# A change to a kernel

A Trainium2 kernel in raw Bass for eight cores. Each change is traced through the code before it is run; then its result is given, and at the end why.

## The inputs

From the reference program:

~~~python
D_MODEL = 1024
BATCH = 1
SEQ = 2048
DEPTH = 1
CONV_WIDTH = D_MODEL
CONV_K = 3
MLA_HEADS = 8
QK_NOPE = 128
QK_ROPE = 64
V_HEAD = 128
Q_LORA = 384
KV_LORA = 256
MLA_WIDTH = MLA_HEADS * V_HEAD
ROPE_THETA = 10000.0
Q_BLOCK = 128
EPS = 1e-6
_SEGMENTS = [CONV_WIDTH, CONV_WIDTH, CONV_WIDTH, CONV_WIDTH,
             Q_LORA, KV_LORA, QK_ROPE, MLA_WIDTH,
             D_MODEL, D_MODEL]
N_IN = int(sum(_SEGMENTS))
SPLIT_POINTS = [int(v) for v in np.cumsum(_SEGMENTS)[:-1]]
kernel_name = "hybrid_conv_mla_gated_merge"
_drawn_inputs = setup_inputs
def setup_inputs(seed: int = 0) -> dict:
    key = jax.random.key(seed)
    ks = jax.random.split(key, 20)
    f32 = jnp.float32
    def w(k, shape, fan_in):
        return jax.random.normal(k, shape, f32) * (fan_in ** -0.5)
    def gain(k, shape):
        return 1.0 + 0.01 * jax.random.normal(k, shape, f32)
    x = jax.random.normal(ks[0], (BATCH, SEQ, D_MODEL), f32)
    c = jax.random.normal(ks[1], (BATCH, D_MODEL), f32)
    positions = jnp.broadcast_to(jnp.arange(SEQ, dtype=jnp.int32)[None, :], (BATCH, SEQ))
    return {
        "x": x,
        "c": c,
        "positions": positions,
        "w_ada": w(ks[2], (DEPTH, D_MODEL, 3 * D_MODEL), D_MODEL) * 0.1,
        "b_ada": 0.01 * jax.random.normal(ks[3], (DEPTH, 3 * D_MODEL), f32),
        "g_pre": gain(ks[4], (DEPTH, D_MODEL)),
        "w_in": w(ks[5], (DEPTH, D_MODEL, N_IN), D_MODEL),
        "conv_w": w(ks[6], (DEPTH, CONV_K, CONV_WIDTH), CONV_K),
        "w_conv_out": w(ks[7], (DEPTH, CONV_WIDTH, D_MODEL), CONV_WIDTH),
        "g_q": gain(ks[8], (DEPTH, Q_LORA)),
        "w_uq": w(ks[9], (DEPTH, Q_LORA, MLA_HEADS * (QK_NOPE + QK_ROPE)), Q_LORA),
        "g_kv": gain(ks[10], (DEPTH, KV_LORA)),
        "w_ukv": w(ks[11], (DEPTH, KV_LORA, MLA_HEADS * (QK_NOPE + V_HEAD)), KV_LORA),
        "w_mla_out": w(ks[12], (DEPTH, MLA_WIDTH, D_MODEL), MLA_WIDTH),
        "w_out": w(ks[13], (DEPTH, D_MODEL, D_MODEL), D_MODEL),
        "g_post": gain(ks[14], (DEPTH, D_MODEL)),
    }
def setup_inputs(seed=0):
    import zlib
    import numpy as np
    out = dict(_drawn_inputs(seed))
    spreads = {}
    factors = {'b_ada': 5.474,
     'g_pre': 8.0,
     'g_q': 22.993,
     'w_uq': 6.15,
     'g_kv': 24.445,
     'w_ukv': 3.416,
     'w_mla_out': 3.444,
     'g_post': 64.0}
    for name, (base, spread) in spreads.items():
        noise = np.random.default_rng([zlib.crc32(name.encode()), seed]).standard_normal(out[name].shape)
        drawn = base * np.exp(spread * noise) if base else spread * noise
        out[name] = __import__('jax').numpy.asarray(drawn.astype(out[name].dtype))
    for name, factor in factors.items():
        out[name] = (out[name] * factor).astype(out[name].dtype)
    return out
~~~

## The kernel

This version passes the check below. Parts that the changes do not touch are left out, as marked.

~~~python
from contextlib import ExitStack
import numpy as np
import concourse.bass as bass
from concourse import mybir
CORES = 8
P = 128
SEQ, D = 2048, 1024
KD = D // P
SB = SEQ // P
RUN = P // CORES
OWN = SB * RUN
TB = OWN // P
CONV_K = 3
PAD = CONV_K - 1
HALO = SB * PAD
EXT = OWN + HALO
EXT_AT = [*range(0, EXT - P, P), EXT - P]
HEADS, NOPE, ROPE, VD = 8, 128, 64, 128
HALF = ROPE // 2
Q_LORA, KV_LORA = 384, 256
KQ, KL = Q_LORA // P, KV_LORA // P
KVW = KV_LORA + ROPE
EPS = 1e-6
ROPE_THETA = 10000.0
SCALE = float((NOPE + ROPE) ** -0.5)
MASKED = -3.0e38
CH = 512
# ... lines 28 to 31 left out
ACT = mybir.ActivationFunctionType
ALU = mybir.AluOpType
AX = mybir.AxisListType
C_BADA = 0
C_GPRE = C_BADA + 3 * KD
C_GQ = C_GPRE + KD
C_CONV = C_GQ + KQ
C_GPOST = C_CONV + CONV_K * KD
C_ROW = C_GPOST + KD
N_CST = C_ROW + 1
ROUND = 12582912.0
def _parts(x, bits, n):
    out = []
    for _ in range(n - 1):
        e = np.floor(np.log2(x))
        step = 2.0 ** (e - bits + 1)
        p = np.floor(x / step) * step
        out.append(float(p))
        x = x - p
    return out + [float(np.float32(x))]
TWO_PI = _parts(2.0 * np.pi, 8, 5)
TURN_STEPS = 2 + 2 * len(TWO_PI)
TAB_STEPS = 2 + 2 * TURN_STEPS + 1
TABLE = SB + TB
RAW = 4
RING, RING_F = 3, 5
RING_START = 6
START = RING + RING_START
AHEAD = 2
UNITS = []
TILES = []
FIRST = KQ + 4
H_GROUPS = [(0, 2), (2, 3), (3, 4), (4, 5), (5, 6), (6, 7), (7, 8)]
H_POOL = 7
BY_POOL = (2, 4)
START_LOW = {3: 0, 6: 1, 7: 2, 10: 3, 11: 4, 12: 5, 14: 6}
START_ROOT = 1
R_AT = 128
ADA_RAW = 7
START_LOADS = [("ada", 0), ("ada", 1), ("ada", 2), ("ada", 3), ("w1", 0), ("ada", 4), ("ada", 5), ("w1", 1), ("ada", 6),
               ("ada", 7), ("w1", 2), ("ada", 8), ("ada", 9), ("w1", 3), ("ada", 10), ("ada", 11), ("w1", 4), ("w1", 5),
               ("ada", 12), ("ada", 13), ("w1", 6), ("ada", 14), ("ada", 15), ("w1", 7), ("w1", 8)]
START_PRODUCTS = [(n, k) for n in range(3) for k in range(4)] + [(n, 4) for n in range(3)] + [(3, k) for k in range(5)] \
    + [(n, 5) for n in range(4)] + [(4, k) for k in range(6)] + [(5, k) for k in range(6)] + [(n, 6) for n in range(6)] \
    + [(6, k) for k in range(7)] + [(n, 7) for n in range(FIRST)]
EXTRA = {}
W_TILES = []
def _unit(kind, i, tile=None):
    if tile is not None and tile not in W_TILES:
        W_TILES.append(tile)
        TILES.append(tile)
    UNITS.append((kind, i, W_TILES.index(tile) if tile is not None else None))
def _plan():
# ... lines 85 to 88 left out
    for i in range(KD):
        for kind in "vcbz":
            _unit(kind, i, ("w1", w1))
            w1 += 1
            if (kind, i) == ("c", 1):
                _unit("qss", 0)
            if kind == "z" and i >= 1:
                TILES.append(("stat", 2 * (i - 1)))
                TILES.append(("stat", 2 * (i - 1) + 1))
    for kind in ("ga", "ya", "zz", "gb"):
        for j in range(KD):
            _unit(kind, j, ("w1", w1))
            w1 += 1
            if kind == "ga":
                TILES.append(("gate", j))
            if kind == "ya" and j < 2:
                TILES.append(("stat", SB - 2 + j))
            if kind == "ya" and j in (5, 6):
                _unit("gg", j - 5)
            if kind == "ga" and j in (1, 4, 7):
                _unit("kvb", j // 3)
    def keys(g):
        for a in (KL, *range(KL)):
            _unit("kt", (g, a))
    def queries(kind, half):
        for tb in range(TB):
            _unit(kind, (tb, half), ("qr", half) if kind == "qr" else None)
    for b in range(SB):
        _unit("kv", b, ("xt", b))
        if 4 <= b < SB - 1:
            EXTRA[len(UNITS) - 1] = [(b // 4 - 1, b % 4)]
        if b in (7, 11, 15):
            keys((b - 7) // 4)
        if b in (3, 7, 11, 15):
            for h in (b // 2 - 1, b // 2):
                _unit("q", h, ("uq", h // 2))
        if b in (6, 9):
            queries("qr", b // 8)
# ... lines 127 to 137 left out
KW_BEHIND = [("w1", 20 + 4 * part) for part in range(KL + 1)]
LAST_GATE = [t for t in W_TILES if t[0] == "w1"][-1]
W_FINAL = len(W_TILES)
# ... lines 141 to 143 left out
UNIT_AT = {(kind, i): n for n, (kind, i, _) in enumerate(UNITS)}
TILE_AT = {t: s for s, t in enumerate(TILES)}
W_AT = {t: j for j, t in enumerate(W_TILES)}
LAST_USE = {}
# ... lines 148 to 150 left out
N_UNITS = len(UNITS)
DEEP = 2 * RAW
DEEP_FROM, DEEP_TO = START + RAW, TILE_AT[("w1", KQ + 5 * KD)]
RAW_PLACE, RAW_TURN, RAW_BEFORE = [], [], []
# ... lines 155 to 163 left out
ROTARY = {}
# ... lines 165 to 167 left out
def tile_width(t):
    kind = t[0]
    if kind in ("uq", "qr"):
        return 2 * Q_LORA
    return 1024
def latent_columns(i):
    n = ROPE if i == KL else P
    return slice(i * P, i * P + n), slice(i * D, i * D + KD * n), n
OL_PAIRS = [[], [0], [1], [2, 3]]
OL_EARLY = SB - 2
F_EARLY = 2
A_UNITS = [[0, 1, 2, 3], [4, 5], [6, 7]] + [[b] for b in range(8, SB)]
EXP_AHEAD = 2
CHUNKS, GROUPS = [], []
# ... lines 182 to 191 left out
CHUNK_N, BANK_USE = {}, {}
# ... lines 193 to 198 left out
SCORE_USES = list(_uses)
SEGMENTS = {}
BLOCK_END = {}
# ... lines 202 to 207 left out
GROUP_N = {}
# ... lines 209 to 211 left out
GROUP_END = [max(s for (u, i, _), s in SEGMENTS.items() if GROUP_N[u, i] == n) for n in range(len(GROUP_N))]
# ... lines 213 to 233 left out
STEPS = attention_steps()
TURNS = {s[0:1] + s[1:]: n for n, s in enumerate(x for x in STEPS if x[0] in ("turn", "out"))}
P_LAST = {}
# ... lines 237 to 239 left out
def build(nc, xo, xtok, pos, cst, crow, gkv, invf, hmask, wada, xall, xt, w1, kvw, uq, qr, uk, uv, mo, wo, out):
    with ExitStack() as ctx:
        sem = lambda name: ctx.enter_context(nc.semaphore(name))
        sems = lambda name, n: [sem(f"{name}{i}") for i in range(n)]
        psum = ctx.enter_context(nc.psum_tensor("psum", [P, 8, CH], F32))
        base = (nc.sbuf_base + 63) // 64 * 64
        def at(name, kib, shape, dt=F32):
            return nc.alloc_sbuf_tensor_at(name, [P] + list(shape), dt, offset=base + int(kib * 1024))
        ones = at("ones", 0, [P])
        ident = at("ident", 0.5, [P])
        ident_b = at("ident_b", 1, [P], BF16)
        mask_b = at("mask_b", 1.25, [P], BF16)
        consts = at("consts", 1.5, [N_CST])
        ada = at("ada", 1.8125, [3 * KD])
        a_col = at("a_col", 1.90625, [KD])
        g_col = at("g_col", 1.9375, [KD])
        scale_b = at("scale_b", 2.78125, [KD])
        x_ss = at("x_ss", 1.96875, [SB])
        r_tok = at("r_tok", 2.03125, [SB])
        st_t = at("st_t", 2.09375, [3, SB])
        kv_ss = at("kv_ss", 2.28125, [SB])
        kv_t = at("kv_t", 2.34375, [4, SB])
        o_ss = at("o_ss", 2.59375, [TB, 2])
        o_t = at("o_t", 2.625, [TB, 4])
        half_mask = at("half_mask", 2.65625, [HALO])
        cos_t = at("cos_t", 2.8125, [TABLE, HALF])
        sin_t = at("sin_t", 5.0625, [TABLE, HALF])
        gkv_row = at("gkv_row", 7.3125, [KV_LORA])
        kv_bias = at("kv_bias", 8.3125, [KVW])
        gg = at("gg", 9.5625, [D])
        row_max = at("row_max", 7.3125, [SB, 4])
        row_sum = at("row_sum", 7.5625, [SB, 4])
# ... lines 272 to 275 left out
        R = 13.5625
# ... lines 277 to 317 left out
        lat = at("lat", R + 20, [8, KVW])
# ... lines 319 to 329 left out
        qt_hi = at("qt_hi", R, [KL, SB, HEADS, RUN], F32R)
        qt_lo = at("qt_lo", R + 16, [KL, SB, HEADS, RUN], F32R)
# ... lines 332 to 379 left out
        m_a_d = nc.dram_tensor("m_a_d", (P, KD, OWN), F32)
        zgate_d = nc.dram_tensor("zgate_d", (P, KD, OWN), F32)
        gate_b_d = nc.dram_tensor("gate_b_d", (P, KD, OWN), F32)
# ... lines 383 to 426 left out
        p_full = sem("p_full")
        p_free = sems("p_free", 8)
        u_act = sem("u_act")
# ... lines 430 to 439 left out
        lt_step = sem("lt_step")
        lt_root = sem("lt_root")
        lat_n = sem("lat_n")
# ... lines 443 to 472 left out
        blk = ctx.enter_context(nc.Block())
        def bank(n):
            return psum[:, n % 8, :]
        def wait_free(eng, n):
            eng.wait_ge(p_free[n % 8], n // 8 + 1)
        def free(ins, n):
            ins.then_inc(p_free[n % 8], 1)
        def unit(*key):
            return UNIT_AT[key]
        def w_split(j):
            if RING <= j < START:
                return start_hi[j - RING], start_lo[j - RING]
            if j < W_FINAL:
                slot = j if j < RING else (j - RING_START) % RING
                return w_hi[:, slot, :], w_lo[:, slot, :]
            f = j - W_FINAL
            return f_hi[:, f % RING_F, :], f_lo[:, f % RING_F, :]
        def w_buffer_free(eng, j):
# ... lines 491 to 493 left out
            if j < W_FINAL:
                before = j - RING if j >= START + RING else j - START
                eng.wait_ge(p_full, LAST_USE[before] + 1)
            elif f < 0:
                eng.wait_ge(s_full, len(CHUNK_N))
# ... lines 499 to 504 left out
        def raw_tile(s):
            place = RAW_PLACE[s]
            return raw_a[:, place, :] if place < RAW else raw_b[:, place - RAW, :]
        def tile_in(eng, t):
            if t[0] == "ada":
                eng.wait_ge(ada_in[t[1] % ADA_RAW], 16 * (t[1] // ADA_RAW + 1))
                return ada_raw[t[1] % ADA_RAW][:]
            s = TILE_AT[t]
            eng.wait_ge(raw_in[RAW_PLACE[s]], 16 * (RAW_TURN[s] + 1))
            return raw_tile(s)[:, 0:tile_width(t)]
        def stop_at(n):
            for m in range(n, -1, -1):
                if UNITS[m][2] is not None:
                    j = min(UNITS[m][2] + AHEAD, W_FINAL - 1)
                    if n < FIRST:
                        j = START + min(n, 1)
                    return TILE_AT[W_TILES[j]]
        ACT_UNITS = {}
        for n, (kind, i, _) in enumerate(UNITS):
# ... lines 524 to 526 left out
        def _(sp):
            def load_ada(i):
                if i >= ADA_RAW:
                    before = i - ADA_RAW
                    by_pool = sum(m <= before for m in BY_POOL)
                    if before in BY_POOL:
                        sp.wait_ge(prod_ready, by_pool)
                    else:
                        sp.wait_ge(ada_done, before + 1 - by_pool)
                sp.dma_start(ada_raw[i % ADA_RAW][:], wada[i]).then_inc(ada_in[i % ADA_RAW], 16)
            source = {"gate": wada, "stat": xall, "w1": w1, "xt": xt, "uq": uq, "qr": qr,
                      "uk": uk, "uv": uv, "mo": mo, "wo": wo}
            def load(s):
                kind, i = t = TILES[s]
                if RAW_PLACE[s] >= RAW and RAW_BEFORE[s] is None:
                    for j in (RING, RING + 1):
                        sp.wait_ge(p_full, LAST_USE[j] + 1)
                if RAW_BEFORE[s] is not None:
                    before = TILES[RAW_BEFORE[s]]
# ... lines 546 to 563 left out
            sp.dma_start(inv_f[:], invf.to_broadcast([P, HALF])).then_inc(pos_in, 16)
            sp.dma_start(gkv_row[:], gkv.to_broadcast([P, KV_LORA])).then_inc(pos_in, 16)
            for s, t in enumerate(TILES):
                if s < START:
# ... lines 568 to 574 left out
                if t == LAST_GATE:
                    for j in range(KD):
                        wait_free(sp, unit("ya", j))
                        wait_free(sp, unit("zz", j))
                    sp.dma_start(m_a_d.ap(), m_a[:]).then_inc(ma_out, 16)
                    sp.dma_start(zgate_d.ap(), zgate[:]).then_inc(zg_out, 16)
                if t == ("xt", 4):
                    for j in range(KD):
                        wait_free(sp, unit("gb", j))
                    sp.dma_start(gate_b_d.ap(), gate_b[:]).then_inc(gb_out, 16)
                if t == ("mo", 0):
                    sp.wait_ge(p_full, unit("q", HEADS - 1) + 1)
                    sp.wait_ge(zg_out, 16)
                    sp.dma_start(zgate2[:], zgate_d.ap()).then_inc(zg_in, 16)
# ... lines 589 to 602 left out
            sp.wait_ge(out_done, 16 * 2 * TB)
        def subtract(eng, out_, x, hi):
            return eng.tensor_tensor(out_, x, hi.bitcast(F32), ALU.subtract)
        def latents(heads, late):
            blocks = slice(OL_EARLY, SB) if late else slice(0, OL_EARLY)
            cols = slice(blocks.start * RUN, blocks.stop * RUN)
            return (o_lat[:, :, heads, blocks].rearrange("p a h b r -> p a h (b r)"),
                    ol_hi[:, :, heads, cols], ol_lo[:, :, heads, cols])
        def latents_low(eng, heads, part, signal):
            x, hi, lo = latents(heads, part == HEADS // 2)
            eng.wait_ge(ol_hi_r, part + 1)
            subtract(eng, lo, x, hi).then_inc(signal, 1)
        def two_heads(pair):
            return slice(2 * pair, 2 * pair + 2)
        @blk.gpsimd
        def _(pool):
            pool.memset(ones[:], 1.0).then_inc(ready, 1)
            pool.memset(ident[:], 0.0).then_inc(ready, 1)
            pool.memset(ident_b[:], 0.0).then_inc(ready, 1)
            pool.wait_ge(ready, 3)
# ... lines 623 to 651 left out
            def key_turn(g):
# ... lines 653 to 659 left out
                for b in range(4):
                    wait_free(pool, unit("kv", 4 * g + b))
                if g >= 1:
                    pool.wait_ge(key_turned, g)
# ... lines 664 to 668 left out
                if g >= 2:
                    pool.wait_ge(p_full, unit("kt", (g - 2, KL)) + 1)
                for d in range(2):
                    pool.tensor_tensor(k_rope[:, g % 2, :, d * ROPE:d * ROPE + HALF], rt_k[:, 0], rt_k[:, 1], ALU.subtract)
# ... lines 673 to 675 left out
            def product_of(m):
                x = tile_in(pool, ("ada", BY_POOL[m]))
                if m >= 1:
                    pool.wait_ge(ada_act, m)
                pool.tensor_tensor(product[:], x, c_row[:], ALU.mult).then_inc(prod_ready, 1)
            def h_low(k):
                pool.wait_ge(hhi_ready, k + 1)
                subtract(pool, h_lo[:, k, :], h_f[:, k, :], h_hi[:, k, :]).then_inc(hlo_p, 1)
            pool.wait_ge(crow_in, 16)
            product_of(0)
# ... lines 686 to 695 left out
        def _(act):
# ... lines 697 to 701 left out
            def prepare(t):
                kind, i = t
                if kind == "stat":
                    x = tile_in(act, t)
                    if i >= 1:
                        act.wait_ge(stat_done, i)
                    act.activation(junk_a[:], x, ACT.Square, accum_out=x_ss[:, i:i + 1]).then_inc(stat_done, 1)
                elif t in W_AT:
                    j = W_AT[t]
                    x = tile_in(act, t)
                    w_buffer_free(act, j)
                    act.activation(w_split(j)[0][:, 0:tile_width(t)], x, ACT.Copy).then_inc(whi, 1)
            def product_sum(m):
                act.wait_ge(prod_ready, m + 1)
                column = BY_POOL[m] // 2 + KD * (BY_POOL[m] % 2)
                act.activation(product[:], product[:], ACT.Copy, accum_out=ada[:, column:column + 1]).then_inc(ada_act, 1)
            def h_block(k):
                g = [g for g, (first, end) in enumerate(H_GROUPS) if first <= k < end][0]
                act.wait_ge(col_step, 2 * g + 3)
                act.wait_ge(xr_ready, 1 + k // (KD // 2))
                for dst in (h_hi, h_f):
                    ins = act.activation(dst[:, k, :], h_f[:, k, :], ACT.Identity, bias=ada[:, k:k + 1],
                                         scale=a_col[:, k:k + 1])
                ins.then_inc(hhi_ready, 1)
# ... lines 726 to 735 left out
            h_block(3)
            for k in range(4, KD):
                prepare(W_TILES[k - 1])
                if k == KD - 1:
                    prepare(W_TILES[FIRST])
                h_block(k)
            for j in range(FIRST + 1, START):
                prepare(W_TILES[j])
            def y_high(i):
                act.wait_ge(y_ready, i + 1)
                act.activation(y_hi[:, i, :], y_t[:, i % 2, :], ACT.Copy).then_inc(yhi_r, 1)
            def key_extra(g, s):
                if s == 1:
                    act.wait_ge(lt_step, 5 * g + 1)
                    act.activation(kv_t[:, 1, 4 * g:4 * g + 4], kv_t[:, 0, 4 * g:4 * g + 4], ACT.Sqrt).then_inc(lt_root, 1)
                if s == 2:
                    four = slice(4 * (g % 2), 4 * (g % 2) + 4)
                    act.wait_ge(lat_n, 4 * g + 4)
                    act.activation(kn_hi[:, 4 * g:4 * g + 4, :], lat[:, four, 0:KV_LORA], ACT.Copy).then_inc(kn_hi_r, 1)
            place = START
            for n, (kind, i, _) in enumerate(UNITS):
                while place <= stop_at(n - 1 if n == unit("kv", SB - 1) else n):
                    prepare(TILES[place])
                    place += 1
                if kind == "qlat":
                    act.wait_ge(p_full, n + 1)
                    act.activation(q_lat[:, i, :], bank(n)[:, 0:OWN], ACT.Copy)
                    free(act.activation(q_sq[:, i, :], bank(n)[:, 0:OWN], ACT.Square), n)
                elif kind == "v":
                    if i == 2:
                        act.wait_ge(qs_step, 1)
                        act.activation(r_q[:, 1, :], r_q[:, 0, :], ACT.Sqrt).then_inc(qs_root, 1)
                    act.wait_ge(p_full, n + 1)
                    if i >= 2:
                        wait_free(act, unit("c", i - 2))
                    act.activation(v_t[:, i % 2, 0:OWN], bank(n)[:, 0:OWN], ACT.Copy).then_inc(u_act, 1)
                    if i == 3:
                        for k in range(KQ):
                            act.wait_ge(qn_f, k + 1)
                            act.activation(qn_hi[:, k, :], q_lat[:, k, :], ACT.Copy).then_inc(qn_hi_r, 1)
                elif kind == "c" and i == KD - 1:
                    act.wait_ge(tab_step, TAB_STEPS)
                    act.activation(s_half[:], ang[:], ACT.Sin, scale=0.5).then_inc(tab_sin, 1)
                    act.activation(sin_t[:], ang[:], ACT.Sin).then_inc(tab_sin, 1)
                elif kind == "b" and i >= 1:
                    y_high(i - 1)
                elif kind in ("z", "zz"):
                    act.wait_ge(p_full, n + 1)
                    if kind == "zz" and i < 2:
                        wait_free(act, unit("z", KD - 2 + i))
                    elif i >= 2:
                        wait_free(act, unit(kind, i - 2))
                    if kind == "z" and i >= 2:
                        act.wait_ge(y_ready, i - 1)
                    act.activation(sg_t[:, i % 2, :], bank(n)[:, 0:OWN], ACT.Sigmoid).then_inc(u_act, 1)
                elif kind in ("ga", "gb"):
                    if kind == "ga" and i == 2:
                        y_high(KD - 1)
                    act.wait_ge(p_full, n + 1)
                    dst = gate_a if kind == "ga" else gate_b
                    free(act.activation(dst[:, i, :], bank(n)[:, 0:OWN], ACT.Sigmoid), n)
                elif kind == "gg":
                    act.wait_ge(p_full, n + 1)
                    free(act.activation(gg[:, i * CH:(i + 1) * CH], bank(n), ACT.Copy), n)
                elif kind == "kvb":
                    cols, _, width = latent_columns(i)
                    act.wait_ge(p_full, n + 1)
                    free(act.activation(kv_bias[:, cols], bank(n)[:, 0:width], ACT.Copy), n)
                elif kind == "kv":
                    if i == 0:
                        act.wait_ge(st_step, 1)
                        act.activation(st_t[:, 1, :], st_t[:, 0, :], ACT.Sqrt).then_inc(st_root, 1)
                    wait_free(act, n)
                    if i >= 1:
                        act.wait_ge(lat_sq, i)
                    act.activation(junk_l[:], lat[:, i % 8, 0:KV_LORA], ACT.Square,
                                   accum_out=kv_ss[:, i:i + 1]).then_inc(lat_sq, 1)
                elif kind == "kt":
                    g, a = i
                    cols = slice(g * CH, (g + 1) * CH)
                    dst = kT_hi[:, a, cols] if a < KL else kr_hi[:, cols]
                    act.wait_ge(p_full, n + 1)
                    act.activation(dst, bank(n), ACT.Copy).then_inc(u_act, 1)
                elif kind == "q":
                    act.wait_ge(p_full, n + 1)
                    act.wait_ge(zg_out, 16)
                    act.wait_ge(ma_out, 16)
                    act.activation(qd_hi[:, i, :], bank(n)[:, 0:OWN], ACT.Copy).then_inc(u_act, 1)
                elif kind == "qrt":
                    tb, half = i
                    act.wait_ge(p_full, n + 1)
                    act.wait_ge(gb_out, 16)
                    dst = qr_s[:, 8 * tb:8 * tb + 8, 4 * half:4 * half + 4, :].rearrange("p b h r -> p h b r")
                    src = bank(n).rearrange("p (h b r) -> p h b r", h=4, b=8)
                    for h in range(4):
                        ins = act.activation(dst[:, h], src[:, h], ACT.Copy)
                    ins.then_inc(u_act, 1)
                elif kind == "qt":
                    h, a = i
                    act.wait_ge(p_full, n + 1)
                    if i == (0, 0):
                        act.wait_ge(gb_out, 16)
                    act.activation(qt_hi[:, a, :, h, :], bank(n)[:, 0:OWN].rearrange("p (b r) -> p b r", r=RUN),
                                   ACT.Copy).then_inc(u_act, 1)
                if n - 2 >= 0 and UNITS[n - 2][0] == "kvb":
                    part = UNITS[n - 2][1]
                    cols, part_i, _ = latent_columns(part)
                    act.wait_ge(kw_scaled, part + 1)
                    act.activation(kw_hi[:, :, cols], kw_raw[:, part_i].rearrange("p (k n) -> p k n", k=KD),
                                   ACT.Copy).then_inc(kw_hi_r, 1)
                for g, step in EXTRA.get(n, []):
                    key_extra(g, step)
            def exponentials(u, first, end):
                for b, c, s_bank, off, w in CHUNKS[u][first:end]:
                    if c == 0:
                        act.wait_ge(nm_ready, b + 1)
                    if off == 0 and u >= 2:
                        act.wait_ge(t_full, P_LAST[u - 2] + 1)
                    act.activation(probs[:, u % 2, off:off + w], psum[:, s_bank, 0:w], ACT.Exp,
                                   bias=neg_max[:, b:b + 1], scale=SCALE,
                                   accum_out=row_sum[:, b, c:c + 1]).then_inc(s_free[s_bank], 1)
            exponentials(0, 0, len(CHUNKS[0]))
            for what, u, i in STEPS:
                if what == "turn":
# ... lines 860 to 862 left out
                    if g >= 3:
                        act.wait_ge(pv_done, GROUP_END[g - 3] + 1)
                    act.activation(pt_hi[:, g % 3, 0:w], psum[:, 4 + k % 2, 0:w], ACT.Copy).then_inc(pt_hi_r, 1)
                    if len(A_UNITS[u]) == 1:
                        exponentials(u, i + EXP_AHEAD, i + EXP_AHEAD + 1)
                    if u == len(A_UNITS) - 1:
                        act.wait_ge(s_full, len(CHUNK_N))
                        early = TURNS["out", u - 1, OL_EARLY - 1]
                        act.wait_ge(t_free[early % 2], early // 2 + 1)
                        for pair in OL_PAIRS[i]:
                            x, hi, _ = latents(two_heads(pair), False)
                            act.activation(hi, x, ACT.Copy).then_inc(ol_hi_r, 1)
                        if i == HEADS // 2 - 1:
                            for f in range(F_EARLY):
                                prepare(W_TILES[W_FINAL + f])
                elif what == "out":
                    k = TURNS[what, u, i]
                    act.wait_ge(t_full, k + 1)
                    for a in range(KL):
                        ins = act.activation(o_lat[:, a, :, i, :],
                                             psum[:, 4 + k % 2, a * P:(a + 1) * P].rearrange("p (h r) -> p h r", r=RUN),
                                             ACT.Copy)
                    ins.then_inc(t_free[k % 2], 1)
                elif what == "softmax" and u + 1 < len(A_UNITS):
                    exponentials(u + 1, 0, EXP_AHEAD if len(A_UNITS[u + 1]) == 1 else len(CHUNKS[u + 1]))
            act.wait_ge(pv_done, len(SEGMENTS))
            act.wait_ge(t_free[(len(TURNS) - 1) % 2], (len(TURNS) + 1) // 2)
            x, hi, _ = latents(slice(0, HEADS), True)
            act.activation(hi, x, ACT.Copy).then_inc(ol_hi_r, 1)
            for f in range(F_EARLY, 4):
                prepare(W_TILES[W_FINAL + f])
            for h in range(HEADS):
                act.wait_ge(f_free[h % 4], h // 4 + 1)
                act.activation(o_hi[:, h, :], o_g[:, h, :], ACT.Copy).then_inc(og_hi_r, 1)
            prepare(W_TILES[W_FINAL + 4])
            for n in range(KD):
                prepare(W_TILES[W_FINAL + RING_F + n])
                act.wait_ge(m_ready, n + 1)
                act.activation(m_hi[:, n, :], m_a2[:, n, :], ACT.Copy).then_inc(m_hi_r, 1)
            for j in range(W_FINAL + RING_F + KD, len(W_TILES)):
                prepare(W_TILES[j])
# ... lines 904 to 914 left out
        def _(dve):
            def newton(r, root, mean, step, done):
                dve.reciprocal(r, root).then_inc(step, 1)
                dve.wait_ge(step, done + 1)
                dve.scalar_tensor_tensor(out=root, in0=r, scalar=-0.5, in1=r, op0=ALU.mult, op1=ALU.mult).then_inc(step, 1)
                dve.wait_ge(step, done + 2)
                dve.tensor_tensor(root, root, mean, ALU.mult).then_inc(step, 1)
                dve.wait_ge(step, done + 3)
                dve.scalar_tensor_tensor(out=r, in0=root, scalar=1.5, in1=r, op0=ALU.add, op1=ALU.mult).then_inc(step, 1)
                dve.wait_ge(step, done + 4)
# ... lines 925 to 927 left out
            def modulation(t, column, done):
                x = tile_in(dve, t)
                if done >= 1:
                    dve.wait_ge(ada_done if t[0] == "ada" else gate_done, done)
                dve.scalar_tensor_tensor(out=junk[:], in0=x, scalar=1.0, in1=c_row[:], op0=ALU.mult, op1=ALU.mult,
                                         accum_out=ada[:, column:column + 1])\
                   .then_inc(ada_done if t[0] == "ada" else gate_done, 1)
            def prepare(t):
                kind, i = t
                if kind == "gate":
                    modulation(t, 2 * KD + i, i)
                elif t in W_AT:
                    j = W_AT[t]
                    cols = slice(0, tile_width(t))
                    hi, lo = w_split(j)
                    dve.wait_ge(whi, j + 1)
                    subtract(dve, lo[:, cols], raw_tile(TILE_AT[t])[:, cols], hi[:, cols]).then_inc(wlo, 1)
            dve.tensor_scalar(scale_b[:], consts[:, C_BADA + KD:C_BADA + 2 * KD], 1.0, None, ALU.add).then_inc(col_step, 1)
            dve.wait_ge(col_step, 1)
# ... lines 947 to 954 left out
            def h_columns(g):
                first, end = H_GROUPS[g]
                last = 2 * end - 1
                dve.wait_ge(ada_done, last + 1 - sum(i <= last for i in BY_POOL))
                if sum(i <= last for i in BY_POOL):
                    dve.wait_ge(ada_act, sum(i <= last for i in BY_POOL))
                m = slice(first, end)
                dve.tensor_tensor(ada[:, m], ada[:, m], consts[:, C_BADA + first:C_BADA + end], ALU.add)
                dve.tensor_tensor(a_col[:, m], ada[:, KD + first:KD + end], scale_b[:, m], ALU.add).then_inc(col_step, 1)
                dve.wait_ge(col_step, 2 * g + 2)
                dve.tensor_tensor(a_col[:, m], a_col[:, m], consts[:, C_GPRE + first:C_GPRE + end], ALU.mult).then_inc(col_step, 1)
            def normed(half):
                dve.wait_ge(rb_ready, 1)
                rows = slice(half * KD // 2, (half + 1) * KD // 2)
                dve.tensor_tensor(h_f[:, rows, :], h_f[:, rows, :],
                                  psum[:, 7, R_AT:R_AT + EXT].unsqueeze(1).to_broadcast([P, KD // 2, EXT]),
                                  ALU.mult).then_inc(xr_ready, 1)
            def h_low(m):
                dve.wait_ge(hhi_ready, m + 1)
                subtract(dve, h_lo[:, m, :], h_f[:, m, :], h_hi[:, m, :]).then_inc(hlo_d, 1)
            dve.wait_ge(crow_in, 16)
            for i in range(2 * KD):
# ... lines 977 to 996 left out
            h_low(KD - 1)
            for j in range(FIRST, START):
                prepare(W_TILES[j])
            def y_low(i):
                dve.wait_ge(yhi_r, i + 1)
                subtract(dve, y_lo[:, i, :], y_t[:, i % 2, :], y_hi[:, i, :]).then_inc(ylo_r, 1)
            def key_extra(g, s):
                blocks = slice(4 * g, 4 * g + 4)
                four = slice(4 * (g % 2), 4 * (g % 2) + 4)
                if s == 0:
                    dve.wait_ge(lat_sq, 4 * g + 4)
                    dve.tensor_scalar(kv_t[:, 0, blocks], kv_ss[:, blocks], 1.0 / KV_LORA, EPS, ALU.mult, ALU.add).then_inc(lt_step, 1)
                if s == 1:
                    dve.wait_ge(lt_root, g + 1)
                    newton(kv_t[:, 2, blocks], kv_t[:, 1, blocks], kv_t[:, 0, blocks], lt_step, 5 * g + 1)
                    for b in range(4):
                        x = lat[:, 4 * (g % 2) + b, 0:KV_LORA]
                        dve.scalar_tensor_tensor(out=x, in0=x, scalar=kv_t[:, 2, 4 * g + b:4 * g + b + 1],
                                                 in1=gkv_row[:], op0=ALU.mult, op1=ALU.mult).then_inc(lat_n, 1)
                if s == (3 if g < SB // 4 - 2 else 2):
                    dve.wait_ge(kn_hi_r, g + 1)
                    subtract(dve, kn_lo[:, 4 * g:4 * g + 4, :], lat[:, four, 0:KV_LORA],
                             kn_hi[:, 4 * g:4 * g + 4, :]).then_inc(kn_lo_r, 1)
            place = START
            for n, (kind, i, _) in enumerate(UNITS):
                while place <= stop_at(n - 1 if n == unit("kv", SB - 1) else n):
                    prepare(TILES[place])
                    place += 1
                x = bank(n)[:, 0:OWN]
                if kind == "v":
                    if i == 6:
                        for k in range(KD):
                            ins = dve.tensor_scalar(b_bc[:, k, :], ones[:], ada[:, k:k + 1], None, ALU.mult)
                        ins.then_inc(bb_ready, 1)
# ... lines 1031 to 1037 left out
                    if i == 4:
                        for k in range(KQ):
                            dve.wait_ge(qn_hi_r, k + 1)
                            subtract(dve, qn_lo[:, k, :], q_lat[:, k, :], qn_hi[:, k, :]).then_inc(qn_lo_r, 1)
                    if i >= 2:
                        wait_free(dve, unit("c", i - 2))
                    dve.wait_ge(u_act, ACT_UNITS[n])
                    free(dve.tensor_tensor(v_t[:, i % 2, OWN:EXT], bank(n)[:, OWN:EXT], half_mask[:], ALU.mult), n)
                elif kind == "c":
                    dve.wait_ge(p_full, n + 1)
                    wait_free(dve, unit("v", i))
                    if i >= 1:
                        dve.wait_ge(cv_step, 3 * i)
# ... lines 1051 to 1065 left out
                elif kind == "b":
                    dve.wait_ge(p_full, n + 1)
                    dve.wait_ge(cv_step, 3 * i + 3)
                    free(dve.tensor_tensor(cv_t[:, i % 2, :], x, cv_t[:, i % 2, :], ALU.mult), n)
                    if i >= 1:
                        y_low(i - 1)
                elif kind == "z":
                    dve.wait_ge(u_act, ACT_UNITS[n])
                    if i >= 2:
                        dve.wait_ge(ylo_r, i - 1)
                    free(dve.tensor_tensor(y_t[:, i % 2, :], x, sg_t[:, i % 2, :], ALU.mult), n)
                    wait_free(dve, n)
                    wait_free(dve, unit("b", i))
                    dve.tensor_tensor(y_t[:, i % 2, :], y_t[:, i % 2, :], cv_t[:, i % 2, :], ALU.mult).then_inc(y_ready, 1)
                    if i == KD - 1:
# ... lines 1081 to 1090 left out
                elif kind == "ya":
                    if i == 3:
# ... lines 1093 to 1100 left out
                        ins.then_inc(diag_ready, 1)
                    dve.wait_ge(p_full, n + 1)
                    wait_free(dve, unit("ga", i))
                    free(dve.tensor_tensor(m_a[:, i, :], x, gate_a[:, i, :], ALU.mult), n)
                elif kind == "zz":
                    dve.wait_ge(u_act, ACT_UNITS[n])
                    free(dve.tensor_tensor(zgate[:, i, :], x, sg_t[:, i % 2, :], ALU.mult), n)
                elif kind == "kvb":
                    _, part_i, width = latent_columns(i)
                    dve.wait_ge(p_full, n + 1)
                    for k in range(KD):
                        cols = kw_raw[:, part_i][:, k * width:(k + 1) * width]
# ... lines 1113 to 1117 left out
                elif kind == "qss":
                    dve.wait_ge(p_full, n + 1)
                    free(dve.tensor_scalar(r_q[:, 0, :], x, 1.0 / Q_LORA, EPS, ALU.mult, ALU.add), n)
                    wait_free(dve, n)
                    dve.sem_inc(qs_step, 1)
                elif kind == "kv":
                    if i == 0:
                        dve.wait_ge(st_root, 1)
                        newton(r_tok[:], st_t[:, 1, :], st_t[:, 0, :], st_step, 1)
                        for j in range(KL + 1):
                            wait_free(dve, unit("kvb", j))
                        wait_free(dve, unit("zz", KD - 1))
                    if i >= 8 and i % 4 == 0:
                        dve.wait_ge(kn_lo_r, i // 4 - 1)
                        dve.wait_ge(kr_step, i // 4 - 1)
                    dve.wait_ge(p_full, n + 1)
                    free(dve.scalar_tensor_tensor(out=lat[:, i % 8, :], in0=bank(n)[:, 0:KVW], scalar=r_tok[:, i:i + 1],
                                                  in1=kv_bias[:], op0=ALU.mult, op1=ALU.add), n)
                elif kind == "kt":
                    g, a = i
                    cols = slice(g * CH, (g + 1) * CH)
                    hi, lo = (kT_hi[:, a, cols], kT_lo[:, a, cols]) if a < KL else (kr_hi[:, cols], kr_lo[:, cols])
                    dve.wait_ge(u_act, ACT_UNITS[n])
                    free(subtract(dve, lo, bank(n), hi), n)
                elif kind == "q":
                    dve.wait_ge(u_act, ACT_UNITS[n])
                    free(subtract(dve, qd_lo[:, i, :], x, qd_hi[:, i, :]), n)
                elif kind == "qr":
# ... lines 1146 to 1148 left out
                    c, s_ = (t[:, SB + tb, :].unsqueeze(1).to_broadcast([P, 4, HALF]) for t in (cos_t, sin_t))
                    dve.wait_ge(p_full, n + 1)
                    dve.wait_ge(rotated, ROTARY[i])
                    dve.tensor_tensor(rt[:, 0], q1, c, ALU.mult)
# ... lines 1153 to 1156 left out
                    if half:
                        dve.wait_ge(p_full, unit("qrt", (tb, 0)) + 1)
                    for d in range(2):
                        dve.tensor_tensor(q_rope[tb][:, :, d * ROPE:d * ROPE + HALF], rt[:, 0], rt[:, 1], ALU.subtract)
                        ins = dve.tensor_tensor(q_rope[tb][:, :, d * ROPE + HALF:(d + 1) * ROPE], rt[:, 2], rt[:, 3], ALU.add)
                    ins.then_inc(rotated, 1)
                elif kind == "qrt":
                    tb, half = i
                    dve.wait_ge(u_act, ACT_UNITS[n])
                    rows = slice(ROPE, P)
                    src = bank(n).rearrange("p (h b r) -> p h b r", h=4, b=8)
                    dst = qr_s[:, 8 * tb:8 * tb + 8, 4 * half:4 * half + 4, :].rearrange("p b h r -> p h b r")
                    for h in range(4):
                        ins = subtract(dve, dst[rows, h], src[rows, h], dst[rows, h])
                    free(ins, n)
                elif kind == "qt":
                    h, a = i
                    dve.wait_ge(u_act, ACT_UNITS[n])
                    if i in ((0, 0), (HEADS // 2, 1)):
                        groups = SB // 4 - 1 + a
                        dve.wait_ge(kn_lo_r, groups)
                        dve.wait_ge(kr_step, groups)
                    free(subtract(dve, qt_lo[:, a, :, h, :], x.rearrange("p (b r) -> p b r", r=RUN), qt_hi[:, a, :, h, :]), n)
                if n >= 3 and UNITS[n - 3][0] == "kvb":
                    part_n = UNITS[n - 3][1]
                    cols, part_i, _ = latent_columns(part_n)
                    dve.wait_ge(kw_hi_r, part_n + 1)
                    subtract(dve, kw_lo[:, :, cols], kw_raw[:, part_i].rearrange("p (k n) -> p k n", k=KD),
                             kw_hi[:, :, cols]).then_inc(kw_lo_r, 1)
                for g, step in EXTRA.get(n, []):
                    key_extra(g, step)
            maxima = [0]
            def row_maximum(u, i):
                b, c, s_bank, _, w = CHUNKS[u][i]
                dve.wait_ge(s_full, CHUNK_N[b, c] + 1)
                dve.tensor_reduce(row_max[:, b, c:c + 1], psum[:, s_bank, 0:w], AX.X, ALU.max).then_inc(mx_step, 1)
                maxima[0] += 1
                if c < b // 4:
# ... lines 1195 to 1216 left out
            for what, u, i in STEPS:
                if what == "scores":
                    row_maximum(u + 1, i)
                elif what == "turn":
                    k, g = TURNS[what, u, i], GROUP_N[u, i]
                    w = P * len(GROUPS[u][i])
                    dve.wait_ge(pt_hi_r, g + 1)
                    subtract(dve, pt_lo[:, g % 3, 0:w], psum[:, 4 + k % 2, 0:w], pt_hi[:, g % 3, 0:w]).then_inc(t_free[k % 2], 1)
                    if u == len(A_UNITS) - 1:
                        for pair in OL_PAIRS[i]:
# ... lines 1227 to 1231 left out
            def gated_low(h):
                dve.wait_ge(og_hi_r, h + 1)
                subtract(dve, o_lo[:, h, :], o_g[:, h, :], o_hi[:, h, :]).then_inc(og_lo_r, 1)
            def gated(h):
                dve.wait_ge(f_full, h + 1)
                if h == 0:
                    dve.wait_ge(zg_in, 16)
                dve.tensor_tensor(o_g[:, h, :], psum[:, h % 4, 0:OWN], zgate2[:, h, :], ALU.mult).then_inc(f_free[h % 4], 1)
# ... lines 1240 to 1251 left out
            def merged_low(n):
                dve.wait_ge(m_hi_r, n + 1)
                subtract(dve, m_lo[:, n, :], m_a2[:, n, :], m_hi[:, n, :]).then_inc(m_lo_r, 1)
            for n in range(KD):
                prepare(W_TILES[W_FINAL + RING_F + n])
# ... lines 1257 to 1271 left out
                def gained(f):
                    half = slice(f * CH, (f + 1) * CH)
                    dve.wait_ge(o_sq_r, 2 * tb + f + 1)
                    dve.tensor_tensor(o_fin[:, tb, half], psum[:, 2 * tb + f, :], gg[:, half], ALU.mult).then_inc(o_gained, 1)
# ... lines 1276 to 1291 left out
        def _(pe):
            def passes(out_, a, b, start, stop):
                pe.matmul(out_, a[0], b[1], start=start, stop=False)
                pe.matmul(out_, a[1], b[0], start=False, stop=False)
                return pe.matmul(out_, a[0], b[0], start=False, stop=stop)
# ... lines 1297 to 1308 left out
            def split_ready(j):
                pe.wait_ge(wlo, j + 1)
            def columns(pair, k, n=P):
                return tuple(x[:, k * n:(k + 1) * n] for x in pair)
            for n, k in START_PRODUCTS:
# ... lines 1314 to 1322 left out
                if k == KD - 1:
                    ins.then_inc(p_full, 1)
            for n, (kind, i, j) in enumerate(UNITS):
                if n < FIRST:
# ... lines 1327 to 1329 left out
                if j is not None:
                    split_ready(j)
                    w = w_split(j)
                o = bank(n)
                if kind in ("v", "c", "b", "z", "ga", "zz", "gb"):
                    width = EXT if kind in "vc" else OWN
                    for k in range(KD):
                        ins = passes(o[:, 0:width], columns(w, k), (h_hi[:, k, 0:width], h_lo[:, k, 0:width]),
                                     k == 0, k == KD - 1)
                elif kind == "ya":
                    for k in range(KD):
                        if i == 0:
                            pe.wait_ge(ylo_r, k + 1)
                        ins = passes(o[:, 0:OWN], columns(w, k), (y_hi[:, k, :], y_lo[:, k, :]), k == 0, k == KD - 1)
                elif kind == "qss":
                    for k in range(KQ):
                        wait_free(pe, unit("qlat", k))
                        ins = pe.matmul(o[:, 0:OWN], ones[:], q_sq[:, k, :], start=k == 0, stop=k == KQ - 1)
                elif kind == "gg":
                    pe.wait_ge(diag_ready, 3)
                    for k in range(4):
                        ins = pe.matmul(o[:, k * P:(k + 1) * P], ones[:], diag[:, 4 * i + k, :], start=True, stop=True,
                                        skip_group_check=True)
                elif kind == "kvb":
                    _, part_i, width = latent_columns(i)
                    x = kw_raw[:, part_i]
                    pe.wait_ge(kw_in, 16 * (KL + 1))
                    pe.wait_ge(bb_ready, 1)
                    for k in range(KD):
                        ins = pe.matmul(o[:, 0:width], b_bc[:, k, :], x[:, k * width:(k + 1) * width], start=k == 0,
                                        stop=k == KD - 1)
                elif kind == "kv":
                    if i == 0:
                        pe.wait_ge(kw_lo_r, KL + 1)
                    for k in range(KD):
                        ins = passes(o[:, 0:KVW], columns(w, k), (kw_hi[:, k, :], kw_lo[:, k, :]), k == 0, k == KD - 1)
                elif kind == "kt":
                    g, a = i
                    if a < KL:
                        pe.wait_ge(lat_n, 4 * g + 4)
                    else:
                        pe.wait_ge(key_turned, g + 1)
# ... lines 1372 to 1391 left out
                elif kind == "qt":
                    h, a = i
                    wait_free(pe, unit("q", h))
                    ins = passes(o[:, 0:OWN], columns(w, KL * (h % 4) + a), (qd_hi[:, h, :], qd_lo[:, h, :]), True, True)
                ins.then_inc(p_full, 1)
            for n in range(N_UNITS - 8, N_UNITS):
                wait_free(pe, n)
# ... lines 1399 to 1490 left out
def kernel(x, c, positions, w_ada, b_ada, g_pre, w_in, conv_w, w_conv_out, g_q, w_uq, g_kv, w_ukv,
# ... lines 1492 to 1496 left out
    def cols(v, n):
        return _np.ascontiguousarray(v.reshape(n, P).T)
    def tiles(w):
        k, n = w.shape
        return w.reshape(k // P, P, n // P, P).transpose(2, 1, 0, 3).reshape(n // P, P, k)
# ... lines 1502 to 1539 left out
        at = _np.concatenate([own, _np.maximum(halo, 0)])
# ... lines 1541 to 1553 left out
    for name, a in maps[0].items():
        args[name] = nc.dram_tensor(f"in_{name}", a.shape, _mybir.dt.from_np(a.dtype), kind="ExternalInput").ap()
    out = nc.dram_tensor("out", (TB, P, D), F32, kind="ExternalOutput").ap()
# ... lines 1557 to 1561 left out
~~~

## The check

Each version is built for the chip and then run in the instruction-level simulator with its race detector on. The run must end, and the outputs must be finite and agree with the reference within bounds. A version can fail by a data race, a semaphore race, a deadlock, NaN or inf, wrong values, a read of memory that it has not written, or a refusal by the build. The simulator fills memory that was never written with NaN and refuses most reads of bytes that still belong to an earlier tile.

## Change 1, to the kernel above

~~~diff
--- before.py
+++ after.py
@@ -107,6 +107,8 @@
                 _unit("gg", j - 5)
             if kind == "ga" and j in (1, 4, 7):
                 _unit("kvb", j // 3)
+            if (kind, j) == ("gb", 0):
+                _unit("gain", 0)
     def keys(g):
         for a in (KL, *range(KL)):
             _unit("kt", (g, a))
@@ -253,6 +255,7 @@
         ada = at("ada", 1.8125, [3 * KD])
         a_col = at("a_col", 1.90625, [KD])
         g_col = at("g_col", 1.9375, [KD])
+        k_gain = at("k_gain", 2.59375, [KL])
         scale_b = at("scale_b", 2.78125, [KD])
         x_ss = at("x_ss", 1.96875, [SB])
         r_tok = at("r_tok", 2.03125, [SB])
@@ -748,6 +751,10 @@
                 if s == 1:
                     act.wait_ge(lt_step, 5 * g + 1)
                     act.activation(kv_t[:, 1, 4 * g:4 * g + 4], kv_t[:, 0, 4 * g:4 * g + 4], ACT.Sqrt).then_inc(lt_root, 1)
+                    act.wait_ge(lt_step, 5 * g + 5)
+                    for b in range(4):
+                        x = lat[:, 4 * (g % 2) + b, 0:KV_LORA]
+                        act.activation(x, x, ACT.Copy, scale=kv_t[:, 2, 4 * g + b:4 * g + b + 1]).then_inc(lat_n, 1)
                 if s == 2:
                     four = slice(4 * (g % 2), 4 * (g % 2) + 4)
                     act.wait_ge(lat_n, 4 * g + 4)
@@ -794,6 +801,10 @@
                     act.wait_ge(p_full, n + 1)
                     dst = gate_a if kind == "ga" else gate_b
                     free(act.activation(dst[:, i, :], bank(n)[:, 0:OWN], ACT.Sigmoid), n)
+                elif kind == "gain":
+                    act.wait_ge(p_full, n + 1)
+                    free(act.activation(k_gain[:], bank(n)[:, 0:KL * P].rearrange("p (a n) -> p a n", a=KL)[:, :, 0],
+                                        ACT.Copy), n)
                 elif kind == "gg":
                     act.wait_ge(p_full, n + 1)
                     free(act.activation(gg[:, i * CH:(i + 1) * CH], bank(n), ACT.Copy), n)
@@ -835,8 +846,9 @@
                     act.wait_ge(p_full, n + 1)
                     if i == (0, 0):
                         act.wait_ge(gb_out, 16)
+                        wait_free(act, unit("gain", 0))
                     act.activation(qt_hi[:, a, :, h, :], bank(n)[:, 0:OWN].rearrange("p (b r) -> p b r", r=RUN),
-                                   ACT.Copy).then_inc(u_act, 1)
+                                   ACT.Copy, scale=k_gain[:, a:a + 1]).then_inc(u_act, 1)
                 if n - 2 >= 0 and UNITS[n - 2][0] == "kvb":
                     part = UNITS[n - 2][1]
                     cols, part_i, _ = latent_columns(part)
@@ -881,7 +893,7 @@
                     for a in range(KL):
                         ins = act.activation(o_lat[:, a, :, i, :],
                                              psum[:, 4 + k % 2, a * P:(a + 1) * P].rearrange("p (h r) -> p h r", r=RUN),
-                                             ACT.Copy)
+                                             ACT.Copy, scale=k_gain[:, a:a + 1])
                     ins.then_inc(t_free[k % 2], 1)
                 elif what == "softmax" and u + 1 < len(A_UNITS):
                     exponentials(u + 1, 0, EXP_AHEAD if len(A_UNITS[u + 1]) == 1 else len(CHUNKS[u + 1]))
@@ -1009,10 +1021,6 @@
                 if s == 1:
                     dve.wait_ge(lt_root, g + 1)
                     newton(kv_t[:, 2, blocks], kv_t[:, 1, blocks], kv_t[:, 0, blocks], lt_step, 5 * g + 1)
-                    for b in range(4):
-                        x = lat[:, 4 * (g % 2) + b, 0:KV_LORA]
-                        dve.scalar_tensor_tensor(out=x, in0=x, scalar=kv_t[:, 2, 4 * g + b:4 * g + b + 1],
-                                                 in1=gkv_row[:], op0=ALU.mult, op1=ALU.mult).then_inc(lat_n, 1)
                 if s == (3 if g < SB // 4 - 2 else 2):
                     dve.wait_ge(kn_hi_r, g + 1)
                     subtract(dve, kn_lo[:, 4 * g:4 * g + 4, :], lat[:, four, 0:KV_LORA],
@@ -1176,7 +1184,9 @@
                         groups = SB // 4 - 1 + a
                         dve.wait_ge(kn_lo_r, groups)
                         dve.wait_ge(kr_step, groups)
-                    free(subtract(dve, qt_lo[:, a, :, h, :], x.rearrange("p (b r) -> p b r", r=RUN), qt_hi[:, a, :, h, :]), n)
+                    free(dve.scalar_tensor_tensor(out=qt_lo[:, a, :, h, :], in0=x.rearrange("p (b r) -> p b r", r=RUN),
+                                                  scalar=k_gain[:, a:a + 1], in1=qt_hi[:, a, :, h, :].bitcast(F32),
+                                                  op0=ALU.mult, op1=ALU.subtract), n)
                 if n >= 3 and UNITS[n - 3][0] == "kvb":
                     part_n = UNITS[n - 3][1]
                     cols, part_i, _ = latent_columns(part_n)
@@ -1345,6 +1355,9 @@
                     for k in range(KQ):
                         wait_free(pe, unit("qlat", k))
                         ins = pe.matmul(o[:, 0:OWN], ones[:], q_sq[:, k, :], start=k == 0, stop=k == KQ - 1)
+                elif kind == "gain":
+                    for a in range(KL):
+                        ins = pe.transpose(o[:, a * P:(a + 1) * P], gkv_row[:, a * P:(a + 1) * P], ident[:])
                 elif kind == "gg":
                     pe.wait_ge(diag_ready, 3)
                     for k in range(4):
~~~

### Trace

1. The hunks, in order.
- `_plan`: unit `("gain", 0)` after `gb` 0, with no tile; later unit numbers rise by one.
- SBUF: `k_gain` at 2.59375 KiB, `[KL]` = 2 fp32, 8 bytes per partition.
- ACT `key_extra`, s = 1: waits `lt_step` 5g+5, scales four `lat` slots in place, increments `lat_n`.
- ACT `gain`: copies two columns of its bank to `k_gain`, frees the bank.
- ACT `qt`: waits for gain's free at (0, 0); `qt_hi` gets `scale=k_gain[:, a:a + 1]`.
- ACT `out`: the same scale into `o_lat`.
- DVE `key_extra`: loses the four products and their `lat_n` increments.
- DVE `qt`: `qt_lo` becomes x * gain - hi.
- PE `gain`: two transposes of `gkv_row` into `bank(n)`.

2. Does the new unit break the numbering? `UNIT_AT`, `N_UNITS` and `EXTRA[len(UNITS) - 1]` come from the list itself. For a unit without a tile, `stop_at(n)` walks back to the `gb` 0 tile. The `kvb` followers at n-2 and n-3 sit after `ga` 1, 4 and 7, so the insertion splits none of them. PE ends every unit with `ins.then_inc(p_full, 1)`, and ACT frees the gain bank exactly once. For unit n this supplies increment n // 8 + 1 of `p_free[n % 8]`. The PE bank wait (lines 1327 to 1329) and the `ACT_UNITS` body (524 to 526) are left out. Gain increments no `u_act`, as `gg` and `kvb` do not. The tail waits for the last eight units, so shifted banks are drained before attention.

3. Does `k_gain` share bytes? `kv_t` at 2.34375 KiB takes 4 * 16 * 4 = 256 bytes and ends at 2.59375. There `o_ss` begins, with TB * 2 = 4 fp32 values, so `k_gain` lies on its first two. Final normalisation writes `o_ss`, and its lines are partly left out. The last `k_gain` read is the last `out` copy. ACT then waits on `t_free[(len(TURNS) - 1) % 2]` before `ol_hi`, and the output projection depends on `ol_hi`. The chain to output statistics therefore follows the last read. Nothing printed writes `o_ss` earlier.

4. Who fills `gkv_row` before PE reads it? SP loads it under `pos_in`, and the gain branch itself has no such wait. The removed DVE read also stood behind no printed wait of its own, so the consuming wait is in left-out lines; `angles` is one of them. If it precedes the angle steps, ACT's `act.wait_ge(tab_step, TAB_STEPS)` at `c` 7 carries it to z 7, `u_act`, `y_ready` and `ylo_r`; PE takes `ylo_r` 8 in `ya` 0. The printed DVE branches for `zz` and `kv` hold no `pos_in` wait. The hidden DVE lines in `z` 7, `kvb` and `ya` 3 all precede `gb` 0, and freed `ya`/`zz` banks lead from DVE to PE. The exact wait cannot be quoted, so some risk remains.

5. Is `ident` ready on PE? Pool writes it near the start under `ready`. PE has passed `diag_ready` 3 in `gg` after `ya` 5; the diagonal's construction is partly hidden. `gkv_row`, `ident` and the bank are fp32. Outputs occupy columns 0:128 and 128:256 of one 2 KiB bank. The second transpose may clear written-bits, but nothing accumulates, and the Trainium skill (PSUM — Partial Sum Buffer) says such clearing leaves the data. Every partition of `gkv_row` holds the same row, so out[p, n] = gkv[128a + p]; column 0 of each block gives `k_gain[p, a]`.

6. Is `row_max`, which aliases `gkv_row`, still written after the read? DVE's maximum waits `s_full` from PE attention, issued after all units and after the last banks' frees. Gain's `p_full` completed before its bank was freed. The old DVE read is gone.

7. Can `key_extra` deadlock or read too early? For g = 0, s0 on DVE makes `lt_step` 1. ACT takes the root and raises `lt_root` to 1; Newton adds four, reaching 5 = 5g+5. The middle group g = 1 goes 6 to 10; g = 3 goes 16 to 20. Its printed body needs no later ACT work once `lt_root` arrives. In units b = 5, 9 and 13 ACT already waited for DVE's free of that same unit through `wait_free(act, n)`. The group 3 placement is left out; the bodies still pair s0, root, Newton and scaling in a workable order.

8. Is the in-place scaling ordered with other users of `lat`? DVE's s0 waits `lat_sq` 4g+4, so the squares finish before `lt_step` permits scaling. ACT scales columns 0:256 only; the key rotation's rope part is 256:320. `lat_n` reaches 4g+4, where ACT's `kn_hi` copy and PE's `kt` both wait. That explicit wait covers ACT's own write-then-read. DVE's `kn_lo` follows `kn_hi_r` g+1, hence after the scaling. At i = 8 and 12 slot reuse retains `kn_lo_r` and `kr_step`.

9. Does each `k_gain` read see the write? At `qt` (0, 0) ACT waits for gain's `p_free`, incremented by the completed copy. DVE's `qt_lo` waits `u_act` for the scaled `qt_hi`, and so follows it. The `out` copies come later on ACT.

10. Are the operands legal? ACT already takes per-partition `scale=a_col[...]`; the Trainium skill (ScalarE: Activation LUTs) gives scale as an immediate or [128,1] operand. Here it is used with `Copy`, a slight builder uncertainty. `qt_lo` has one PSUM tensor, one SBUF tensor and an SBUF pointer. Its shapes are [128, 16, 16], and all start at partition 0.

11. Are the values kept? Scores contract the latent index: (g q) · (r lat) replaces q · (r g lat). In `qt`, partitions are that index within block a, matching `k_gain[:, a]`. The value side uses ungained `kn`; `out` has latents on partitions, 128 per a, and the gain returns there. Low is x * g minus rounded high, so the split retains its precision. The printed bias and rope columns carry no gain.

12. The riskiest new access is PE's read of `gkv_row`, closed as far as printed by the `tab_step` wait feeding `ylo_r`, with the actual `pos_in` line hidden. The next is the moved `lat` scaling, closed by `act.wait_ge(lt_step, 5 * g + 5)`. No fault was found; the forecast is a pass.

Verdict before the run: it passes the check (chance of passing: 86 in 100).

### Result

The version passed the check. It also gave the right result on a Trainium2 chip.

## Why change 1 passed

A near version read memory that it had not written, or went out of bounds:

~~~text
RuntimeError: Attempt to read data for sbuf tensor kv_bias_70 (id: 27) accessed memory that's potentially conflicting with
  - k_gain_57 (line 249, 
~~~

From that version to this one:

~~~diff
--- before.py
+++ after.py
@@ -256,5 +256,5 @@
         a_col = at("a_col", 1.90625, [KD])
         g_col = at("g_col", 1.9375, [KD])
-        k_gain = at("k_gain", 9.5, [KL])
+        k_gain = at("k_gain", 2.59375, [KL])
         scale_b = at("scale_b", 2.78125, [KD])
         x_ss = at("x_ss", 1.96875, [SB])
~~~

`k_gain` shares its bytes with another tensor, so it is right only if the two lives do not meet. At 2.59375 KiB it starts exactly where `kv_t` ends (2.34375 KiB plus 4 * 16 * 4 = 256 bytes) and takes the first 8 of the 16 bytes of `o_ss`. The uses of `o_ss` are not printed. No printed line touches it before the last `k_gain` read, the `out` copy with `scale=k_gain[:, a:a + 1]`. After it ACT waits `t_free[(len(TURNS) - 1) % 2]` before the last `ol_hi` part, so work that depends on that part comes later.

The near version differs only in `at("k_gain", 9.5, [KL])`. `kv_bias` starts at 8.3125 KiB and holds 320 fp32, 1280 bytes, so it ends at 9.5625 KiB. At 9.5 KiB `k_gain` lies on its columns 304 and 305. The `gain` unit comes after the last `kvb`, so its copy overwrites bias values that the `kv` products still read through `in1=kv_bias[:]`. The message names `kv_bias` as read and `k_gain` as conflicting; that this read is the `kv` one is likely. The rule, that most reads of bytes belonging to another tile are refused, comes from the check and the message. What the near version does on a chip is not run.

The trace in hindsight. Step 3 decided it: it placed `k_gain` right after `kv_t`, on the first two values of `o_ss`, and followed the last `out` copy to the `t_free` wait. The sums hold: 4 fp32 in `o_ss`, and five `lt_step` counts per group, so 5, 10 and 20. The trace rested on left-out lines for the `o_ss` writers (step 3), the `pos_in` wait and identity order (steps 4 and 5) and group 3's placement (step 7). The passing simulation shows no fault in the program's `gkv_row` order and accepts the `Copy` scale that step 10 doubted; the separate chip run gave right values.

To carry over. When a new small tensor is put at a hand-chosen SBUF offset, compute its end and the ends of its neighbours in bytes, and check that any tensor it overlaps has its last read or write before, or its first write after, the newcomer's own life.
